# A change to a kernel

A Trainium2 kernel in Tile. Each change is traced through the code before it is run; then its result is given, and at the end why.

## The inputs

From the reference program:

~~~python
D_MODEL = 1024
BATCH = 1
SEQ = 512
DEPTH = 1
HEAD_DIM = 64
DILATED_GROUPS = ((128, 1), (512, 4), (2048, 16))
N_DIL = len(DILATED_GROUPS)
HEADS_PER_GROUP = 8
N_ATTN_HEADS = N_DIL * HEADS_PER_GROUP
ATTN_WIDTH = N_ATTN_HEADS * HEAD_DIM
ATTN_OUT_WIDTH = HEADS_PER_GROUP * HEAD_DIM
ATTN_BLOCK = 128
N_REL_BUCKETS = 32
REL_MAX_DISTANCE = 2048
D_INNER = 2 * D_MODEL
SSM_HEAD_DIM = 64
N_SSM_HEADS = D_INNER // SSM_HEAD_DIM
N_SSM_GROUPS = 4
HEADS_PER_SSM_GROUP = N_SSM_HEADS // N_SSM_GROUPS
D_STATE = 128
CONV_WIDTH = 4
SSD_CHUNK = 128
XBC_WIDTH = D_INNER + 2 * N_SSM_GROUPS * D_STATE
N_BRANCHES = 2
D_FF = -(-8 * D_MODEL // (3 * 256)) * 256
IN_PROJ_WIDTH = 3 * ATTN_WIDTH + D_INNER + XBC_WIDTH + N_SSM_HEADS + N_BRANCHES * D_MODEL
EPS = 1e-6
kernel_name = "hybrid_dilated_attn_ssd_gated_block"
_drawn_inputs = setup_inputs
def setup_inputs(seed: int = 0) -> dict:
    key = jax.random.key(seed)
    ks = jax.random.split(key, 20)
    f32 = jnp.float32
    nrm = lambda k, shape, scale: jax.random.normal(k, shape, f32) * scale
    dt0 = jnp.exp(jax.random.uniform(ks[5], (DEPTH, N_SSM_HEADS), f32, math.log(1e-3), math.log(1e-1)))
    return {
        "x": nrm(ks[0], (BATCH, SEQ, D_MODEL), 1.0),
        "norm1_w": 1.0 + nrm(ks[1], (DEPTH, D_MODEL), 0.02),
        "w_in": nrm(ks[2], (DEPTH, D_MODEL, IN_PROJ_WIDTH), D_MODEL ** -0.5),
        "conv_w": nrm(ks[3], (DEPTH, CONV_WIDTH, XBC_WIDTH), CONV_WIDTH ** -0.5),
        "conv_b": nrm(ks[4], (DEPTH, XBC_WIDTH), 0.02),
        "dt_bias": dt0 + jnp.log(-jnp.expm1(-dt0)),
        "a_log": jnp.log(jax.random.uniform(ks[6], (DEPTH, N_SSM_HEADS), f32, 1.0, 16.0)),
        "d_skip": 1.0 + nrm(ks[7], (DEPTH, N_SSM_HEADS), 0.1),
        "ssm_norm_w": 1.0 + nrm(ks[8], (DEPTH, D_INNER), 0.02),
        "w_attn_branch": nrm(ks[9], (DEPTH, ATTN_OUT_WIDTH, D_MODEL), ATTN_OUT_WIDTH ** -0.5),
        "w_ssm_branch": nrm(ks[10], (DEPTH, D_INNER, D_MODEL), D_INNER ** -0.5),
        "w_out": nrm(ks[11], (DEPTH, D_MODEL, D_MODEL), D_MODEL ** -0.5),
        "norm2_w": 1.0 + nrm(ks[12], (DEPTH, D_MODEL), 0.02),
        "w_ffn_in": nrm(ks[13], (DEPTH, D_MODEL, 2 * D_FF), D_MODEL ** -0.5),
        "w_ffn_out": nrm(ks[14], (DEPTH, D_FF, D_MODEL), D_FF ** -0.5),
        "rel_bias": nrm(ks[15], (N_REL_BUCKETS, N_ATTN_HEADS), 0.5),
        "final_norm_w": 1.0 + nrm(ks[16], (D_MODEL,), 0.02),
    }
def setup_inputs(seed=0):
    import zlib
    import numpy as np
    out = dict(_drawn_inputs(seed))
    spreads = {}
    factors = {'norm1_w': 3.174,
     'conv_b': 3.836,
     'ssm_norm_w': 5.367,
     'norm2_w': 4.333,
     'final_norm_w': 23.35,
     'd_skip': 41.698}
    for name, (base, spread) in spreads.items():
        noise = np.random.default_rng([zlib.crc32(name.encode()), seed]).standard_normal(out[name].shape)
        drawn = base * np.exp(spread * noise) if base else spread * noise
        out[name] = __import__('jax').numpy.asarray(drawn.astype(out[name].dtype))
    for name, factor in factors.items():
        out[name] = (out[name] * factor).astype(out[name].dtype)
    return out
~~~

## The kernel

This version passes the check below. Parts that the changes do not touch are left out, as marked.

~~~python
from contextlib import ExitStack
import numpy as np
import concourse.bass as bass
import concourse.tile as tile
from concourse import mybir
from concourse._compat import with_exitstack
F32 = mybir.dt.float32
F32R = mybir.dt.float32r
AF = mybir.ActivationFunctionType
ALU = mybir.AluOpType
P = 128
S = 512
D = 1024
KD = D // P
NCH = S // P
HEADS = 8
NSH = 32
NG = 4
DFF = 2816
NF = DFF // P
EPS = 1e-6
NEG = -1e30
WARM = 10
EARLY = 3
OUT_ORDER = (0, 4, 1, 5, 2, 6, 3, 7)
EARLY_Z = (1, 3, 5, 7, 8, 9, 10, 11, 13, 15)
EARLY_X = (0, 1)
PAIRED_Z = ((0, 2), (4, 6))
# ... lines 29 to 35 stand in the diff
OREL = (0, 383, 638)
NREL = 893
_c = 0
PRM = {}
for _n, _w in (("n1", 8), ("n2", 8), ("nf", 8), ("nsw", 16), ("cw", 96), ("cb", 24), ("dsk", 16), ("dtb", 32), ("alog", 32)):
    PRM[_n] = (_c, _c + _w)
    _c += _w
NPRM = _c
class Weights:
    def __init__(self, nc, pool, chunks, dma_ahead=2, split_ahead=1, added=()):
        self.nc, self.pool, self.chunks, self.added = nc, pool, chunks, added
        self.da, self.sa = dma_ahead, split_ahead
        self.i = self.loaded = self.split = 0
        self.raw, self.parts = {}, {}
    def pieces(self, i, kt):
        return [slice(k, k + 1) for k in range(kt)] if i == 0 else [slice(0, kt)]
    def load(self, ahead=None, between=None):
        while self.loaded < min(len(self.chunks), self.i + (self.da if ahead is None else ahead) + 1):
            i = self.loaded
            src = self.chunks[i]
            kt, n = src.shape[1:]
            t = self.pool.tile([P, KD * P], F32, tag="wraw", name=f"wraw{i}")[:, : kt * n]
            v = t.rearrange("p (k n) -> p k n", n=n)
            for ks in self.pieces(i, kt):
                self.nc.sync.dma_start(v[:, ks, :], src[:, ks, :])
                if between:
                    between.pop(0)()
            self.raw[i] = t
            self.loaded += 1
    def fill(self, ahead=None, between=None):
        self.load(ahead)
        while self.split < min(len(self.chunks), self.i + (self.sa if ahead is None else ahead) + 1):
            i = self.split
            kt, n = self.chunks[i].shape[1:]
            r = self.raw.pop(i)
# ... lines 71 to 76 left out
            for ks in self.pieces(i, kt) if i not in self.added else ():
# ... lines 78 to 80 left out
                if between:
                    between.pop(0)()
            self.parts[i] = tuple(t.rearrange("p (k n) -> p k n", n=n) for t in (hi, lo)) + (kt,)
            self.split += 1
    def next(self):
        self.fill()
        p = self.parts.pop(self.i)
        self.i += 1
        return p
class Pairs:
    def __init__(self, nc, wp, fw, pairs, depth=2):
        self.nc, self.wp, self.fw, self.pairs, self.depth = nc, wp, fw, pairs, depth
        self.raw, self.sums, self.left = {}, {}, {}
    def parts(self, pool, tag, name):
        return tuple(pool.tile([P, KD * P], F32R, tag=tag % n, name=f"{name}_{n}", bufs=3) for n in ("hi", "lo"))
    def load(self, n):
        if n >= len(self.pairs) or n in self.raw:
# ... lines 98 to 103 left out
        self.raw[n] = r1, r2
    def added(self, hi, lo, raw, src):
        act = self.nc.scalar
        act.activation(hi, raw, AF.Copy)
        act.activation(lo, hi.bitcast(F32), AF.Copy, scale=-1.0)
        self.nc.gpsimd.dma_start(lo.rearrange("p (k n) -> p k n", n=P), src, accum_op=ALU.add)
    def first(self, n, add=True):
# ... lines 111 to 113 left out
        if add:
            self.added(hi, lo, self.raw[n][0], self.pairs[n][0])
        else:
            self.nc.scalar.activation(hi, self.raw[n][0], AF.Copy)
            self.nc.vector.tensor_sub(lo, self.raw[n][0], hi)
# ... lines 119 to 126 left out
    def sums13(self, n):
        if n >= len(self.pairs) or (n, "s1") in self.left:
            return
        r1, r2 = self.raw[n]
# ... lines 131 to 134 left out
    def sums24(self, n):
        if n >= len(self.pairs):
            return
        r1, r2 = self.raw[n]
        t = self.fw.tile([P, KD * P], F32, tag="s24", name=f"s24_{n}")
        self.nc.vector.tensor_add(t[:, :S], self.sums.pop(n)[:, :S], r1[:, :S])
        self.nc.vector.tensor_add(t[:, S:], r1[:, S:], t[:, :S])
        self.split(n, t, ("s2", "s4"), "fS24")
    def last(self, n, add=True):
# ... lines 144 to 146 left out
        r = self.raw.pop(n)[1][:, S:]
# ... lines 148 to 154 left out
def trunk(ctx: ExitStack, tc: tile.TileContext, xT, w_in, w_v, w_dt, w_attn, w_ssm, w_out, w_fi, w_fo,
# ... lines 156 to 165 left out
    cst = ctx.enter_context(tc.tile_pool(name="cst", bufs=1))
    wp = ctx.enter_context(tc.tile_pool(name="wp", bufs=3))
    def shift(pool, name, size):
        nc.vector.memset(pool.tile([P, size // 4], F32, name=f"shift_{name}"), 0.0)
    shift(ctx.enter_context(tc.tile_pool(name="edge", bufs=1, side="right")), "edge", 320)
    psp = ctx.enter_context(tc.tile_pool(name="psp", bufs=5, space=bass.MemoryType.PSUM))
    drm = ctx.enter_context(tc.tile_pool(name="drm", bufs=1, space=bass.MemoryType.DRAM))
# ... lines 173 to 185 left out
    def advance(work):
        while work:
# ... lines 188 to 190 left out
            except StopIteration:
                work.pop(0)
# ... lines 193 to 204 left out
    def project(ps, rhs, first=True, last=True, w=None, fine=False):
# ... lines 206 to 215 left out
    def split(pool, src, tag, i, tags=None):
        hi = pool.tile([P, S], F32R, tag=f"{tag}h{i}", name=f"{tag}h{i}_{cnt[0]}")
        lo = pool.tile([P, S], F32R, tag=f"{tag}l{i}", name=f"{tag}l{i}_{cnt[0]}")
# ... lines 219 to 221 left out
    def square_sums(ps, sq, first, last):
        for tt in range(sq.shape[1] // P):
            mm(ps[:, tt * 64 : tt * 64 + 64], sq[:, tt * P : tt * P + P], ones[:, :64], start=first and tt == 0, stop=last)
# ... lines 225 to 231 left out
    def mean_pow(pool, parts, n, eps, tag):
        ps = bank()
        for i, sq in enumerate(parts):
            square_sums(ps, sq, i == 0, i == len(parts) - 1)
        return inv_root(pool, ps, parts[0].shape[1] // P, n, eps, tag)
    def spread(r):
        pb = bank()
        for tt in range(r.shape[1]):
            turn(pb[:, tt * P : tt * P + P], r[:, tt : tt + 1].to_broadcast([P, P]))
        return pb
    def rel_rows(pool):
        for g in range(3):
            n = LREL[g]
            oneh, rv = [pool.tile([P, S], F32, tag=f"rel{i}", name=f"rel{i}_{g}") for i in range(2)]
# ... lines 246 to 255 left out
        return v_d[g].rearrange("(i r) d -> i r d", r=4)
    def values(ps, g, c, rows, keep, at=None):
        h, l, kt = wst.next()
        for tt in range(NCH):
            for k in range(kt):
                xh, xl = [x[:, tt * P : tt * P + P] for x in rows[c * kt + k]]
                mm(ps[tt], xh, h[:, k, :], start=(c == 0 and k == 0), stop=False)
                mm(ps[tt], xh, l[:, k, :], start=False, stop=False)
                mm(ps[tt], xl, h[:, k, :], start=False, stop=(c == 3 and k == kt - 1))
            if c == 3:
                keep(tt)
            if at is not None:
                if (c, tt) in at:
                    at[c, tt]()
            elif tt % 2:
                hook(tt == 3)
    ssc_cm = tc.tile_pool(name="ssc", bufs=1, reuse_waits="tile")
    ssc = ssc_cm.__enter__()
    tri = ssc.tile([P, P], F32, name="tri")
    hct = ssc.tile([P, P], F32, name="hcw")
    hcw, r1c, hcn = hct[:, :96], hct[:, 96 : 96 + NCH], hct[:, 100:116]
    hcb = ssc.tile([P, 96], F32, name="hcb")[:, :24]
    relb = ssc.tile([33, 32], F32, name="relb")[:, :24]
    dt, la, nla, te, eE, steps_in = [ssc.tile([P, P], F32, name=n) for n in ("dt", "la", "nla", "te", "eE", "sin")]
    relw = [drm.tile([HEADS, LREL[g]], F32, name=f"relw{g}") for g in range(3)]
    la_d = drm.tile([NSH, S], F32, name="la_d")
    h1_d = drm.tile([P, KD, S], F32, name="h1_d")
    v_d = [drm.tile([S, S], F32, name=f"v_d{g}") for g in range(3)]
    v_t = [v.rearrange("(c p) d -> p c d", p=P) for v in v_d]
    qk_d = [drm.tile([P, 2, S], F32, name=f"qk_d{i}") for i in range(12)]
# ... lines 286 to 292 stand in the diff
    HS = S // 2
    B11, T1, B22, T3, T2, B21, T4, B12 = range(8)
    tw_cm = tc.tile_pool(name="tw", bufs=1, reuse_waits="tile", side="right")
    twp = tw_cm.__enter__()
    shift(twp, "tw", 320)
    TW = {T1: 0, T2: 1, T3: 2, T4: 3}
    tw = [tuple(twp.tile([P, 4, HS], F32R, name=f"tw{n}{p}") for n in "hl") for p in range(4)]
    shift(twp, "tw_end", 192)
    order = tc.manual_schedule(engines={mybir.EngineType.PE, mybir.EngineType.DVE, mybir.EngineType.Activation})
    order.__enter__()
    s1_cm = tc.tile_pool(name="s1", bufs=1, reuse_waits="tile")
    s1 = s1_cm.__enter__()
    xu = [tuple(s1.tile([P, S], F32R, name=f"xu{n}{k}") for n in "hl") for k in range(KD)]
    v01 = s1.tile([P, NCH, S], F32, name="v01")
    s0_cm = tc.tile_pool(name="s0", bufs=1, reuse_waits="tile")
    s0 = s0_cm.__enter__()
    if True:
        t128 = s0.tile([P, S], F32, name="t128")
        ssum = s0.tile([P, S], F32, name="ssum")
        col = s0.tile([P, 64], F32, name="col")[:, :32]
        wd = s0.tile([P, KD, 32], F32, name="wd")
        sid = s0.tile([P, 64], F32, name="sid")
        xt = [s0.tile([P, S], F32, name=f"x{k}") for k in range(KD)]
        rb1 = s0.tile([P, S], F32, name="rb1")
        def load_x(k):
            nc.sync.dma_start(xt[k], xT[k * P : (k + 1) * P, :])
        nc.scalar.dma_start(prm, prm_d)
        wst.load(0, [lambda: load_x(0), lambda: load_x(1)])
        for k in (2, 3):
            load_x(k)
        wst.load(1)
        for k in range(4, KD):
            load_x(k)
# ... lines 326 to 336 left out
        pv = [bank("mm") for _ in range(NCH)]
# ... lines 338 to 340 left out
        sqs = []
        def split_x(k):
# ... lines 343 to 350 left out
            sqs.append(q)
# ... lines 352 to 362 left out
        def column_sums():
            for k in range(KD):
                r = slice(32 * (k % 4), 32 * (k % 4) + 32)
                mm(pq[r, :], col, sqs[k], start=(k < 4), stop=(k >= 4))
# ... lines 367 to 383 left out
        xm = {}
        def normalised(ks):
            for k in ks:
                xm[k] = s0.tile([P, S], F32, tag="xm", name=f"xm{k}", bufs=4)
                ev.scalar_tensor_tensor(xm[k], xt[k], par("n1", k), rb1, op0=ALU.mult, op1=ALU.mult)
# ... lines 389 to 391 left out
                act.activation(hi, xm[k], AF.Copy)
                ev.tensor_sub(lo, xm[k], hi)
        def factors(p):
            f = s0.tile([P, 4, HS], F32, tag="tf", name=f"tf{p}", bufs=2)
            (b11, b12), (b21, b22) = [[xm[k][:, :HS], xm[k][:, HS:]] for k in (p, p + 4)]
# ... lines 397 to 407 left out
        at = {
# ... lines 409 to 418 left out
        for c in range(NCH):
            if c == 2:
                order.__exit__(None, None, None)
                order = tc.manual_schedule(engines={mybir.EngineType.PE})
                order.__enter__()
            values(pv, 0, c, xu, keep, at)
        holder = {}
        plan1 = _pair_plan()
        def first_pairs():
            s0_cm.__exit__(None, None, None)
            fw_cm = tc.tile_pool(name="fw1", bufs=1, reuse_waits="tile", side="right")
            holder["fw"] = fw_cm
            holder["fi"] = Pairs(nc, wp, fw_cm.__enter__(), [(w_in[a], w_in[b]) for a, b, _ in plan1], 3)
# ... lines 432 to 435 left out
        at = {
# ... lines 437 to 448 left out
        pv = [bank("mm") for _ in range(NCH)]
        for c in range(NCH):
            values(pv, 1, c, xu, keep1, at)
    order.__exit__(None, None, None)
    s1_cm.__exit__(None, None, None)
    fi = holder["fi"]
    pairs_cm = tc.tile_pool(name="p1", bufs=1, reuse_waits="tile")
    p1 = pairs_cm.__enter__()
# ... lines 457 to 473 left out
    def copied(pool, ps, tag, n, view=lambda ps: ps):
        t = pool.tile([P, HS], F32, tag=tag, name=f"{tag}_{n}_{cnt[0]}", bufs=2)
        ps = view(ps)
        out = t if len(ps.shape) == 2 else t.rearrange("p (r i) -> p r i", r=4)
# ... lines 478 to 527 left out
    def decay_rows():
# ... lines 529 to 532 left out
        gp.dma_start(la_d, laf)
# ... lines 534 to 539 left out
    def convolved(src, t, acc, th, out, negated=False):
        w = lambda i: hcn[:, (t - 20) * 4 + i : (t - 20) * 4 + i + 1] if negated else hcw[:, t * 4 + i : t * 4 + i + 1]
        act.activation(acc, src, AF.Identity, bias=hcb[:, t : t + 1], scale=w(3))
        for d in range(1, 4):
            ev.scalar_tensor_tensor(acc[:, d:], src[:, : S - d], w(3 - d), acc[:, d:], op0=ALU.mult, op1=ALU.add)
        act.activation(th, acc, AF.Tanh)
        ev.scalar_tensor_tensor(out, th, 1.0, acc, op0=ALU.add, op1=ALU.mult)
    def finished(n, i, src):
        kind, at = plan1[n][2]
        if kind == "qk":
            nc.sync.dma_start(qk_d[n][:, i], src)
        elif kind == "gate":
            act.activation(src, src, AF.Tanh, scale=-0.5 if i else 0.5)
            nc.sync.dma_start(gate_d[at[i]], src)
        elif kind == "z":
            th = p1.tile([P, S], F32, tag="cth", name=f"cth{n}_{i}", bufs=2)
            act.activation(th, src, AF.Tanh, scale=0.5)
            ev.scalar_tensor_tensor(th, th, -1.0 if i else 1.0, src, op0=ALU.add, op1=ALU.mult)
            nc.gpsimd.dma_start(zs_d[at[i]], th)
        else:
            acc, th = [p1.tile([P, S], F32, tag=a, name=f"{a}{n}_{i}", bufs=2) for a in ("cacc", "cth")]
            convolved(src, at + 4 * i, acc, th, th, i == 1)
            nc.gpsimd.dma_start(xf_d[at + 4 * i], th)
# ... lines 563 to 572 left out
    order.__enter__()
    before = None
    NP = len(fi.pairs)
    chain = softplus()
    for n in range(NP):
# ... lines 578 to 582 left out
        r, q, c1, c5 = heads.pop(n)
# ... lines 584 to 595 left out
        if before:
            finish1(*before)
        product(q, fi, factor, n, "s4", B22, False, True)
        ev.tensor_add(place(ga, n, 1), view_of(n)(q), u2)
        fi.load(n + 3)
        fi.sums24(n + 1)
        product(r, fi, factor, n, "s3", T3, False, False)
        gb = p1.tile([P, S], F32, tag="gb", name=f"gb{n}", bufs=3)
        ev.tensor_add(place(gb, n, 1), view_of(n)(r), c5)
        finished(n, 0, ga)
        before = n, r, gb
        if 3 <= n < 7:
            for _ in range(5):
                next(chain, None)
        elif n == 8:
            decays()
        elif n == 9:
            decay_rows()
        elif n > 9:
            next(rel, None)
        if n == NP - 1:
            wst = Weights(nc, wp, *_chunk_plan(w_in, w_v, w_attn, w_ssm, w_out))
            wst.fill(1)
    finish1(*before)
    order.__exit__(None, None, None)
    pairs_cm.__exit__(None, None, None)
    holder["fw"].__exit__(None, None, None)
    tw_cm.__exit__(None, None, None)
    halves = [slice(e * 64, e * 64 + 64) for e in range(2)]
    vs = {}
# ... lines 626 to 631 stand in the diff
        def skewed(g, h, w):
            row = relw[g][h : h + 1]
            return bass.AP(row.tensor, row.offset, [[1, P], [1, w]])
        def softmax_pair(hp, q, k):
            nat = lambda d: d.rearrange("(b p) e -> p b e", p=P)
            stp = lambda d: d.rearrange("(i r) e -> i r e", r=4)
            Ls, Ts = [], []
            m0 = tl([P, NCH, 2], "m0", f"m0_{hp}", 2)
            m1 = tl([P, NCH, 2], "m1", f"m1_{hp}", 2)
            for e in range(2):
                h = 2 * hp + e
                T0 = tl([P, 256], "T0", f"T0_{h}", 2)
                T1 = tl([P, 256], "T1", f"T1_{h}", 2)
                nc.sync.dma_start(T0, skewed(0, h, 256))
                nc.sync.dma_start(T1[:, :P], skewed(1, h, P))
                nc.sync.dma_start(T1[:, P:], skewed(2, h, P))
                Ts.append((T0, T1))
                Ls.append((tl([P, 896], "L0", f"L0_{h}", 4), tl([P, 1024], "L1", f"L1_{h}", 4)))
            for e in range(2):
                L0, T0 = Ls[e][0], Ts[e][0]
                pa, pb = bank(), bank()
                for b in range(4):
                    o = (pa[:, :P], pa[:, P:384], pb[:, :256], pb[:, 256:])[b]
                    qs, ks = slice(b * P, b * P + P), slice(max(b - 1, 0) * P, (b + 1) * P)
                    mm(o, q[0][:, e, qs], k[0][0][:, e, ks], start=(b in (0, 2)), stop=False)
                    mm(o, q[0][:, e, qs], k[0][1][:, e, ks], start=False)
                T0 = T0[:, ::-1]
                ttr(L0[:, :P], pa[:, :P], T0[:, P:], m0[:, 0, e : e + 1])
                ttr(L0[:, P:384], pa[:, P:384], T0, m0[:, 1, e : e + 1])
                ttr(L0[:, 384:640], pb[:, :256], T0, m0[:, 2, e : e + 1])
# ... lines 662 to 678 left out
            m0p = tl([P, NCH, 2], "m0p", f"m0p_{hp}", 2)
            m1n = tl([P, NCH, 2], "m1n", f"m1n_{hp}", 2)
# ... lines 681 to 683 left out
            nm0 = tl([P, NCH, 2], "nm0", f"nm0_{hp}", 2)
            nm1 = tl([P, NCH, 2], "nm1", f"nm1_{hp}", 2)
# ... lines 686 to 689 left out
            d0 = tl([P, NCH, 2], "d0", f"d0_{hp}", 2)
            d1 = tl([P, NCH, 2], "d1", f"d1_{hp}", 2)
# ... lines 692 to 699 left out
            d1n = tl([P, NCH, 2], "d1n", f"d1n_{hp}", 2)
# ... lines 701 to 703 left out
            for e in range(2):
                L0, L1 = Ls[e]
                P0 = tl([P, 896], "P0", f"P0_{hp}_{e}", 2)
                P1 = tl([P, 1024], "P1", f"P1_{hp}_{e}", 2)
# ... lines 708 to 710 left out
                        pt = bank()
                        for i in range(m):
                            turn(pt[:, i * P : i * P + P], src[:, (s + i) * P : (s + i + 1) * P])
                        if s == 0:
                            act.activation(dst[:, : m * P], pt[:, : m * P], AF.Copy)
                        else:
                            ev.tensor_copy(dst[:, s * P : (s + m) * P], pt[:, : m * P])
                PT.append((P0, P1))
                yield
            o0, o1 = bank(), bank()
            hc = [slice((2 * hp + e) * 64, (2 * hp + e + 1) * 64) for e in range(2)]
            for j in range(4):
                w = 256 if j < 3 else P
                for e in range(2):
                    mm(o0[halves[e], j * P : j * P + w], vt[0][:, j, hc[e]], PT[e][0][:, j * 256 : j * 256 + w], start=(j == 0))
            for r in range(4):
                for g in (1, 2):
                    for e in range(2):
                        mm(o1[halves[e], r * P : r * P + P], vt[g][:, r, hc[e]], PT[e][1][:, (2 * r + g - 1) * P : (2 * r + g) * P],
                           start=(r == 0 and g == 1))
            rd = tl([P, NCH, 2], "rd", f"rd_{hp}", 2)
            ev.tensor_add(rd, d0, d1n)
            ev.reciprocal(rd, rd)
            rdw = tl([P, NCH, P], "ot", f"rdw_{hp}", 2)
            gp.tensor_copy(rdw.rearrange("p b (e d) -> p b e d", e=2), rd.unsqueeze(3).to_broadcast([P, NCH, 2, 64]))
            pr = bank()
            for b in range(4):
                turn(pr[:, b * P : b * P + P], rdw[:, b])
            t = tl([P, S], "ot", f"ot{hp}", 2)
            act.activation(perm(t), regular(o1), AF.Copy)
# ... lines 741 to 747 stand in the diff
        raw, qs, ks = {}, {}, {}
        def load_heads(hp, groups=range(3)):
# ... lines 750 to 761 stand in the diff
                act.activation(q[a, e, :], rq[a, :], AF.Copy, scale=-0.125)
                ev.scalar_tensor_tensor(q[b, e, :], rq[a, :], -0.125, q[a, e, :].bitcast(F32), op0=ALU.mult, op1=ALU.subtract)
                act.activation(k[a, e, :], rk[a, :], AF.Copy)
                gp.tensor_copy(k[b, e, :], k[a, e, :])
                ev.tensor_sub(kz[0][a, e, :], rk[a, :], k[a, e, :])
            qs[hp], ks[hp] = [q], [(k, kz[0])]
        def class_heads(hp):
            if hp == 4:
                return
            for g in (1, 2):
                rq, rk = [raw.pop((hp, g, i)) for i in range(2)]
                qh, ql = [ap.tile([P, S], F32R, tag=f"q{g}{n}", name=f"q{g}{n}_{hp}") for n in "hl"]
                act.activation(qh, rq, AF.Copy, scale=-0.125)
                ev.scalar_tensor_tensor(ql, rq, -0.125, qh.bitcast(F32), op0=ALU.mult, op1=ALU.subtract)
                kh, kl = kz[g][:, 0], kz[g][:, 1]
                for e in range(2):
                    a = halves[e]
                    act.activation(kh[a, e, :], rk[a, :], AF.Copy)
                    ev.tensor_sub(kl[a, e, :], rk[a, :], kh[a, e, :])
                qs[hp].append((qh, ql))
                ks[hp].append((kh, kl))
            load_heads(hp + 1)
        def attention():
            pend = {}
            def step(hp):
                if hp < 4:
                    if hp not in pend:
                        pend[hp] = softmax_pair(hp, qs[hp], ks[hp])
                    next(pend[hp])
            class_heads(0)
            yield
            step(0)
            yield
            step(0)
            first_heads(1)
            yield
            yield
            step(0)
            yield
            for hp in range(4):
# ... lines 802 to 807 stand in the diff
                if hp < 3:
                    step(hp + 1)
                    yield
                step(hp)
                yield
                step(hp)
                if hp < 3:
                    first_heads(hp + 2)
                    yield
                    step(hp + 1)
                    yield
# ... lines 819 to 825 stand in the diff
                gp.memset((kz[g][halves[1 - e], :, e, :] if g else kz[g][halves[1 - e], e, :]).bitcast(F32), 0.0)
        first_heads(0)
        load_heads(0, (1, 2))
        nc.sync.dma_start(vt[0], v_t[0])
        nc.sync.dma_start(vt[1], by_class(1))
        pv = [bank("mm") for _ in range(NCH)]
        def stage2(tt):
            if tt % 2 == 0:
                vs[0] = tl([P, 2 * S], "P1", f"vs2_{tt}", 2)
            act.activation(vs[0][:, (tt % 2) * S : (tt % 2) * S + S], pv[tt], AF.Copy)
            if tt % 2:
                nc.sync.dma_start(v_t[2][:, tt - 1 : tt + 1, :], vs[0].rearrange("p (c d) -> p c d", c=2))
            if tt == 3:
                nc.sync.dma_start(vt[2], by_class(2))
        quick.append([attention()])
        for c in range(4):
            values(pv, 2, c, xn, stage2)
        for i, t in enumerate(EARLY_Z):
            ps = project(bank("mm"), xn)
            z = tl([P, S], "zs", f"ze{t}", 2)
            act.activation(z, ps, AF.Tanh, scale=0.5)
            if i < COPIED_Z:
                zc = tl([P, S], "zc", f"zc{t}", 1)
                act.activation(zc, ps, AF.Copy)
                ps = zc
            ev.scalar_tensor_tensor(z, z, 1.0, ps, op0=ALU.add, op1=ALU.mult)
            nc.sync.dma_start(zs_d[t], z)
# ... lines 853 to 873 stand in the diff
            xw = sp.tile([P, 3, 2, 64], F32, tag="xw", name=f"xw{t}", bufs=2)
            de = te.rearrange("p (c h) -> p c h", h=32)[:, 0:3, h0 : h0 + 2]
            ev.tensor_mul(xw, x_tm[:, 0:3, :].rearrange("p c (e d) -> p c e d", e=2), de.unsqueeze(3).to_broadcast([P, 3, 2, 64]))
            a = sp.tile([P, 2, S], F32, tag="a", name=f"a{t}", bufs=2)
            own = la.rearrange("p (c h) -> p h c", h=32)[:, h0 : h0 + 2]
            by_chunk = lambda t: t.rearrange("p e (c n) -> p e c n", n=P)
            ev.tensor_tensor(by_chunk(a), by_chunk(lab), own.unsqueeze(3).to_broadcast([P, 2, NCH, P]), ALU.min)
            for e in range(2):
                for c in range(NCH):
                    i = c * 32 + h0 + e
                    cs = slice(c * P, c * P + P)
                    act.activation(a[:, e, cs], a[:, e, cs], AF.Exp, bias=nla[:, i : i + 1])
            ev.tensor_mul(a, a, cbm.rearrange("p c n -> p (c n)").unsqueeze(1).to_broadcast([P, 2, S]))
            ce = sp.tile([P, 2, S - P], F32, tag="ce", name=f"ce{t}", bufs=2)
            act.activation(ce, lab[:, :, P:], AF.Exp)
            gp.tensor_mul(ce, ce, Cf[:, P:].unsqueeze(1).to_broadcast([P, 2, S - P]))
            yield
            pst = bank()
            for c in range(3):
                mm(pst[:, c * P : c * P + P], Bt[:, c, :], xw[:, c].rearrange("p e d -> p (e d)"), start=(c == 0))
            Sx = sp.tile([P, 3, P], F32, tag="S", name=f"S{t}", bufs=2)
            act.activation(Sx[:, 0, :], pst[:, :P], AF.Copy)
            for c in (1, 2):
                for e in range(2):
                    i = c * 32 + h0 + e
                    ev.scalar_tensor_tensor(Sx[:, c, e * 64 : e * 64 + 64], Sx[:, c - 1, e * 64 : e * 64 + 64], eE[:, i : i + 1],
                                            pst[:, c * P + e * 64 : c * P + e * 64 + 64], op0=ALU.mult, op1=ALU.add)
            yield
            py = bank()
            hr = [slice(e * 64, e * 64 + 64) for e in range(2)]
# ... lines 904 to 907 left out
            for c in range(1, NCH):
                for e, er in enumerate(hr):
                    mm(py[er, c * P : c * P + P], Sx[:, c - 1, er], ce[:, e, (c - 1) * P : c * P], start=False)
            y = sp.tile([P, S], F32, tag="yg", name=f"yg{t}", bufs=5)
            ev.scalar_tensor_tensor(y, xf.pop(t), par("dsk", t), py, op0=ALU.mult, op1=ALU.add)
            dump(f"y{t}", y)
            gp.tensor_mul(y, y, zs.pop(t))
            yg[t] = y
            if t % 4 == 0:
                yg[g, "s"] = sp.tile([P, S], F32, tag="sqs", name=f"sqs{g}", bufs=1)
                act.activation(yg[g, "s"], y, AF.Square)
            else:
                sq = sp.tile([P, S], F32, tag="sq", name=f"sq{t}", bufs=1)
                act.activation(sq, y, AF.Square)
                gp.tensor_add(yg[g, "s"], yg[g, "s"], sq)
# ... lines 923 to 925 left out
        def group_end(g):
            r = mean_pow(sp, [yg.pop((g, "s"))], 512, 4.0 * EPS, "gn")
            yield
            pb = spread(r)
            rb = sp.tile([P, S], F32, tag="gnb", name=f"gnb{g}")
            act.activation(rb, pb, AF.Copy)
            yield
            for t in range(4 * g, 4 * g + 4):
                y = yg.pop(t)
                ev.scalar_tensor_tensor(y, y, par("nsw", t), rb, op0=ALU.mult, op1=ALU.mult)
                dump(f"ssm{t}", y)
                cnt[0] += 1
                ssm[t] = split(holder["ssm"], y, "ssm", t % 8)
                if t % 2:
                    yield
        def first_half(j):
            ps = project(bank("mm"), [ssm[i] for i in range(8)])
            sbr[j] = sbrp.tile([P, S], F32, tag=f"sbr{j}", name=f"sbr{j}")
            act.activation(sbr[j], ps, AF.Copy)
        def transposed(src, tag, bufs, name, t=None):
            out = sp.tile([P, NCH, P], F32, tag=tag, name=name, bufs=bufs)
            def go():
                pt = bank()
                for c in range(NCH):
                    turn(pt[:, c * P : c * P + P], src[:, c * P : c * P + P])
                if t is None:
                    act.activation(out, pt.rearrange("p (c n) -> p c n", c=NCH), AF.Copy)
                else:
                    heads = lambda x: x.rearrange("p c (e d) -> p c e d", e=2)
                    steps = dt.rearrange("p (c h) -> p c h", h=32)[:, :, 2 * t : 2 * t + 2]
                    ev.tensor_mul(heads(out), heads(pt.rearrange("p (c n) -> p c n", c=NCH)),
                                  steps.unsqueeze(3).to_broadcast([P, NCH, 2, 64]))
            late.append(go)
            return out
        sbr_cm = tc.tile_pool(name="sbr", bufs=1, reuse_waits="tile", side="right")
        sbrp = sbr_cm.__enter__()
# ... lines 962 to 979 stand in the diff
            Bt = transposed(Bf, "Bt", 2, f"Bt{g}")
            cbm = sp.tile([P, NCH, P], F32, tag="cbm", name=f"cbm{g}", bufs=2)
            def scores(Bf=Bf, Cf=Cf, cbm=cbm):
                pc = bank()
                for c in range(NCH):
                    mm(pc[:, c * P : c * P + P], Bf[:, c * P : c * P + P], Cf[:, c * P : c * P + P], start=(c == 0))
                ev.tensor_mul(cbm, pc.rearrange("p (c n) -> p c n", c=NCH), tri.unsqueeze(1).to_broadcast([P, NCH, P]))
            late.append(scores)
            for p in range(4):
# ... lines 989 to 1006 stand in the diff
                else:
                    ps = project(bank("mm"), xn)
                    th = sp.tile([P, S], F32, tag="th", name=f"thz{t}", bufs=2)
                    act.activation(th, ps, AF.Tanh, scale=0.5)
                    ev.scalar_tensor_tensor(zs[t], th, 1.0, ps, op0=ALU.add, op1=ALU.mult)
# ... lines 1012 to 1018 stand in the diff
                    gated(j)
# ... lines 1020 to 1026 stand in the diff
            nc.sync.dma_start(gate_d[KD + j], t[:, 0])
            ev.scalar_tensor_tensor(sbr[j], t[:, 0], 1.0, sbr[j], op0=ALU.add, op1=ALU.mult)
# ... lines 1029 to 1034 stand in the diff
    merged = []
    for j in range(KD):
        t1 = mgp.tile([P, S], F32, tag="th", name=f"g1_{j}", bufs=2)
        nc.sync.dma_start(t1, gate_d[KD + j])
        ps = project(bank("mm"), [ssm[8 + i] for i in range(8)])
        ev.scalar_tensor_tensor(t1, t1, 1.0, ps, op0=ALU.add, op1=ALU.mult)
        ev.tensor_add(t1, t1, sbr[j])
        dump(f"mg{j}", t1)
        merged.append(split(mgp, t1, "mg", j))
    ssm_cm.__exit__(None, None, None)
    sbr_cm.__exit__(None, None, None)
    xn_cm.__exit__(None, None, None)
    fr_cm = tc.tile_pool(name="fr", bufs=1, reuse_waits="tile", side="right")
    fr = fr_cm.__enter__()
    shift(fr, "fr", 320)
    fw_cm = tc.tile_pool(name="fw", bufs=1, reuse_waits="tile", side="right")
    fwp = fw_cm.__enter__()
    tmp_cm = tc.tile_pool(name="h1", bufs=1, reuse_waits="tile", side="right")
    tmp = tmp_cm.__enter__()
    right = [tuple(fr.tile([P, 7, HS], F32R, name=f"fr{n}{p}") for n in "hl") for p in range(4)]
    fi = Pairs(nc, wp, fwp, [(w_fi[j], w_fi[NF + j]) for j in range(NF)])
    shift(fr, "end", 128)
    def rights(p, f, sl):
        hi, lo = right[p]
        act.activation(hi[:, sl, :], f[:, sl, :], AF.Copy)
        ev.tensor_sub(lo[:, sl, :], f[:, sl, :], hi[:, sl, :])
    ssq = None
    ff = None
    for i, j in enumerate(OUT_ORDER):
        t = tmp.tile([P, S], F32, tag="t", name=f"h1_{j}", bufs=2)
        nc.scalar.dma_start(t, xT[j * P : (j + 1) * P, :])
        ps = project(bank("mm"), merged)
        ev.scalar_tensor_tensor(t, ps, 0.5, t, op0=ALU.mult, op1=ALU.add)
# ... lines 1068 to 1084 left out
        sq = tmp.tile([P, S], F32, tag="sq", name=f"sq2_{j}", bufs=2)
        act.activation(sq, t, AF.Square)
        if i == 0:
            ssq = fr.tile([P, S], F32, name="ssq2")
            ev.tensor_copy(ssq, sq)
        else:
            ev.tensor_add(ssq, ssq, sq)
# ... lines 1092 to 1103 left out
    tmp_cm.__exit__(None, None, None)
    mg_cm.__exit__(None, None, None)
    fp = ctx.enter_context(tc.tile_pool(name="ffn", bufs=1, reuse_waits="tile"))
    rb2 = fp.tile([P, S], F32, name="rb2")
    rb2h = fp.tile([P, S], F32, name="rb2h")
    def second_norm():
        r = mean_pow(fr, [ssq], D, EPS, "n2")
        def rows():
            pb = spread(r)
            act.activation(rb2, pb, AF.Copy)
            act.activation(rb2h, pb, AF.Copy, scale=-0.5)
        late.append(rows)
# ... lines 1116 to 1130 left out
    order.__enter__()
    before = None
    out_w = Weights(nc, wp, _out_plan(w_fo))
    for n in range(NF):
# ... lines 1135 to 1141 left out
        r, q, c1, c5 = heads.pop(n)
# ... lines 1143 to 1163 left out
        th = fp.tile([P, S], F32, tag="fth", name=f"fth{n}", bufs=1)
        act.activation(th, g, AF.Tanh, scale=0.5)
# ... lines 1166 to 1168 left out
        ev.scalar_tensor_tensor(g, th, 1.0, g, op0=ALU.add, op1=ALU.mult)
        ev.tensor_mul(us[:, half[1]], us[:, half[1]], g[:, half[1]])
        before = n, r, g, us
    sums = [bank("mm") for _ in range(2)]
    wh, wl, kt = out_w.next()
    for k in range(kt):
        if k == 1:
            finish(*before)
            fw_cm.__exit__(None, None, None)
            fr_cm.__exit__(None, None, None)
            hp_ = ctx.enter_context(tc.tile_pool(name="ho", bufs=1, reuse_waits="tile", side="right"))
# ... lines 1180 to 1185 left out
    order.__exit__(None, None, None)
# ... lines 1187 to 1194 left out
    for j in range(KD - 1):
# ... lines 1196 to 1205 left out
        sq = fp.tile([P, S], F32, tag="fth", name=f"sq3_{j}", bufs=1)
        act.activation(sq, t, AF.Square)
        if j == 0:
            ssq = fp.tile([P, S], F32, tag="ssq", name="ssq3")
            gp.tensor_copy(ssq, sq)
        else:
            gp.tensor_add(ssq, ssq, sq)
        act.activation(t, t, AF.Copy, scale=par("nf", j))
    j = KD - 1
    parts = [out_w.next() for _ in range(0, NF, 8)]
    out_v = outT.rearrange("(j p) t -> p j t", p=P)
    def last_block(ps, cs, at):
        i = 0
        for h, l, kt in parts:
            for k in range(kt):
# ... lines 1221 to 1224 left out
                if i in at:
                    at[i]()
                i += 1
    def last_norm(hf, ps, pq):
        cs = slice(hf * HS, hf * HS + HS)
        t = h1[j]
        add = fp.tile([P, HS], F32, tag="c1", name=f"add{j}_{hf}", bufs=2)
        ev.tensor_mul(add, ps, rb2h[:, cs])
        ev.tensor_add(t[:, cs], t[:, cs], add)
        sq = fp.tile([P, HS], F32, tag="c5", name=f"sq4_{hf}", bufs=2)
        act.activation(sq, t[:, cs], AF.Square)
        yield
        square_sums(pq, sq, False, True)
# ... lines 1238 to 1252 left out
    with tc.manual_schedule(engines={mybir.EngineType.PE, mybir.EngineType.DVE, mybir.EngineType.Activation}):
        ps = [bank("mm") for _ in range(2)]
        pq = [bank() for _ in range(2)]
# ... lines 1256 to 1260 left out
        for _ in n1:
            pass
def _chunk_plan(w_in, w_v, w_attn, w_ssm, w_out):
    halves = []
    plan = [w_v[2, c] for c in range(4)] + [w_in[Z0 + t] for t in EARLY_Z] + [w_in[X0 + t] for t in EARLY_X]
    attention = len(plan)
    for t in range(4 * NG):
        plan += [w_in[i + t] for i, stored in ((X0, EARLY_X), (Z0, STORED_Z)) if t not in stored]
        plan += [w_attn[j] for j in ATTN_AT.get(t, ())]
# ... lines 1270 to 1275 left out
def _pair_plan():
    rest = [(B0 + g, C0 + g, ("bc", 16 + g)) for g in range(NG)] + [(Z0 + a, Z0 + b, ("z", (a, b))) for a, b in PAIRED_Z]
    gates = [(a, b, ("gate", (a - G0, b - G0))) for a, b in PAIRED_GATES]
    plan = [(Q0 + 4 * g + hp, K0 + 4 * g + hp, ("qk", None)) for hp in range(4) for g in range(3)]
# ... lines 1280 to 1307 left out
def _blocks(w):
    k, n = w.shape
# ... lines 1310 to 1346 left out
def kernel(**inputs):
# ... lines 1348 to 1351 left out
    args = [nc.dram_tensor(n, a.shape, F32, kind="ExternalInput").ap() for n, a in arrays.items()]
# ... lines 1353 to 1357 left out
~~~

## The check

Each version is built for the chip and then run in the instruction-level simulator with its race detector on. The run must end, and the outputs must be finite and agree with the reference within bounds. A version can fail by a data race, a semaphore race, a deadlock, NaN or inf, wrong values, a read of memory that it has not written, or a refusal by the build. The simulator fills memory that was never written with NaN and refuses most reads of bytes that still belong to an earlier tile. Tile gives a tile its slot at its first write; tiles of one tag take their slots in the order in which the code first writes them, while other ready work may be reordered; a deadlock over slots is found when the kernel is built.

## Change 1, to the kernel above

~~~diff
--- before.py
+++ after.py
@@ -29,7 +29,7 @@
 STORED_Z = EARLY_Z + tuple(t for p in PAIRED_Z for t in p)
 COPIED_Z = 4
 HALF_AT = {11: range(KD)}
-ATTN_AT = {2: (0, 1), 3: (2, 3), 4: (4, 5), 5: (6, 7)}
+ATTN_AT = {3: (0,), 4: (1, 2), 5: (3, 4), 6: (5, 6), 7: (7,)}
 Q0, K0, Z0, X0, B0, C0, G0 = 0, 12, 24, 40, 56, 60, 64
 PAIRED_GATES = tuple((G0 + j, G0 + j + 1) for j in range(0, KD, 2))
 LREL = (383, 255, 255)
@@ -286,7 +286,7 @@
     gate_d = {j: drm.tile([P, S], F32, name=f"gate_d{j}") for j in range(2 * KD)}
     ga_d = [drm.tile([P, S], F32, name=f"ga_d{j}") for j in range(KD)]
     zs_d = {t: drm.tile([P, S], F32, name=f"zs_d{t}") for t in STORED_Z}
-    xf_d = {t: drm.tile([P, S], F32, name=f"xf_d{t}") for t in EARLY_X + tuple(range(16, 24))}
+    xf_d = {t: drm.tile([P, S], F32, name=f"xf_d{t}") for t in range(16, 24)}
     attn_d = [drm.tile([P, S], F32, name=f"attn_d{i}") for i in range(4)]
     xn_cm = tc.tile_pool(name="xn", bufs=1, reuse_waits="tile", side="right")
     xnp = xn_cm.__enter__()
@@ -626,6 +626,20 @@
     mscr = [drm.tile([S, 2], F32, name=f"mscr{i}") for i in range(4)]
     nscr = [drm.tile([S, 2], F32, name=f"nscr{i}") for i in range(4)]
     dscr = [drm.tile([S, 2], F32, name=f"dscr{i}") for i in range(4)]
+    both_cm = tc.tile_pool(name="both", bufs=1, reuse_waits="tile")
+    both = both_cm.__enter__()
+    RAW = {(0, 0): "Cf0", (0, 1): "Cf1", (1, 0): "xf0", (1, 1): "xf1", (2, 0): "xf2", (2, 1): "Bf"}
+    bc, labs, xf = {}, {}, {}
+    def load_bc(g):
+        bc[g] = [both.tile([P, S], F32, tag=n, name=f"{n}_{g}") for n in ("Bf", f"Cf{g % 2}")]
+        for i in range(2):
+            nc.sync.dma_start(bc[g][i], xf_d[16 + g + 4 * i])
+    def rows(t):
+        labs[t] = both.tile([P, 2, S], F32, tag=f"lab{t % 2}", name=f"lab_{t}")
+        nc.sync.dma_start(labs[t], la_d[2 * t : 2 * t + 2, :].partition_broadcast(P))
+    def new_x(t):
+        xf[t] = both.tile([P, S], F32, tag=f"xf{t % 3}", name=f"xf_{t}")
+        return xf[t]
     with tc.tile_pool(name="ap", bufs=1, reuse_waits="tile") as ap:
         def tl(shape, tag, name, bufs):
             return ap.tile(shape, F32, tag=tag, name=name, bufs=bufs)
@@ -741,7 +755,7 @@
             ev.tensor_add(t, t, o0)
             ev.tensor_mul(t, t, pr)
             dump(f"attn{hp}", t)
-            (nc.sync if hp < 3 else nc.gpsimd).dma_start(attn_d[hp], t)
+            nc.sync.dma_start(attn_d[hp], t)
             yield
         def ttr(out, ps, T, m):
             ev.tensor_tensor_reduce(out, ps, T, 1.0, -3.0e38, op0=ALU.add, op1=ALU.max, accum_out=m)
@@ -750,12 +764,13 @@
             if hp < 4:
                 for g in groups:
                     for i in range(2):
-                        raw[hp, g, i] = tl([P, S], f"r{g}{i}", f"r{g}{i}_{hp}", 1)
+                        raw[hp, g, i] = both.tile([P, S], F32, tag=RAW[g, i], name=f"r{g}{i}_{hp}")
                         nc.sync.dma_start(raw[hp, g, i], qk_d[3 * hp + g][:, i])
         def first_heads(hp):
             if hp == 4:
                 return
-            q, k = [ap.tile([P, 2, S], F32R, tag=f"{n}0", name=f"{n}0_{hp}", bufs=1) for n in "qk"]
+            q = ap.tile([P, 2, S], F32R, tag="q0", name=f"q0_{hp}")
+            k = both.tile([P, 2, S], F32R, tag="lab1", name=f"k0_{hp}")
             rq, rk = [raw.pop((hp, 0, i)) for i in range(2)]
             for e in range(2):
                 a, b = halves[e], halves[1 - e]
@@ -802,6 +817,10 @@
                 if hp < 3:
                     step(hp + 1)
                     yield
+                else:
+                    load_bc(0)
+                    for t in EARLY_X[:2]:
+                        rows(t)
                 class_heads(hp + 1)
                 step(hp)
                 yield
@@ -819,7 +838,7 @@
         vt = [tl([P, NCH, S], f"vt{g}", f"vt{g}", 1) for g in range(3)]
         shift(ap, "ap", 512)
         kz = {g: tl([P, 2, 2, S], f"k{g}", f"k{g}", 1).bitcast(F32R) for g in (1, 2)}
-        kz[0] = tl([P, 2, S], "k0l", "k0l", 1).bitcast(F32R)
+        kz[0] = both.tile([P, 2, S], F32, tag="lab0", name="k0l").bitcast(F32R)
         load_heads(0, (0,))
         for g in (0, 1, 2):
             for e in range(2):
@@ -853,21 +872,16 @@
         for t in EARLY_X:
             ps = project(bank("mm"), xn)
             acc, th = [tl([P, S], "zs", f"{a}{t}", 2) for a in ("xacc", "xth")]
-            convolved(ps, t, acc, th, th)
-            nc.sync.dma_start(xf_d[t], th)
+            convolved(ps, t, acc, th, new_x(t))
         drain()
         del quick[:]
     sbr = [None] * KD
     ssm = [None] * 16
     with tc.tile_pool(name="sp", bufs=1, reuse_waits="tile") as sp:
         yg = {}
-        zs, xf, xm = {}, {}, {}
-        for tag, shape, bufs in (("yg", [P, S], 5), ("sqs", [P, S], 1), ("sq", [P, S], 1), ("S", [P, 3, P], 2), ("ce", [P, 2, S - P], 2)):
+        zs, xm = {}, {}
+        for tag, shape, bufs in (("yg", [P, S], 5), ("sqs", [P, S], 1), ("sq", [P, S], 1), ("S", [P, 3, P], 2), ("ce", [P, 2, S - P], 2), ("xw", [P, 3, 2, 64], 2)):
             sp.tile(shape, F32, tag=tag, name=f"{tag}_first", bufs=bufs)
-        def rows(t):
-            lab = sp.tile([P, 2, S], F32, tag="lab", name=f"lab{t}", bufs=2)
-            nc.sync.dma_start(lab, la_d[2 * t : 2 * t + 2, :].partition_broadcast(P))
-            return lab
         def pair(t, g, Bt, Cf, cbm, lab):
             h0 = 2 * t
             x_tm = xm.pop(t)
@@ -962,18 +976,12 @@
         ssm_cm = tc.tile_pool(name="ssm", bufs=1, reuse_waits="tile", side="right")
         holder["ssm"] = ssm_cm.__enter__()
         quick += [[], []]
-        bc = {}
-        def load_bc(g):
-            bc[g] = [sp.tile([P, S], F32, tag=n, name=f"{n}{g}", bufs=b) for n, b in (("Bf", 1), ("Cf", 2))]
-            for i in range(2):
-                nc.sync.dma_start(bc[g][i], xf_d[16 + g + 4 * i])
         def gated(j):
             g = sbrp.tile([P, S], F32, tag=f"sbr{j}", name=f"ga{j}")
             nc.sync.dma_start(g, gate_d[j])
             ps = project(bank("mm"), attn)
             ev.scalar_tensor_tensor(g, g, 1.0, ps, op0=ALU.add, op1=ALU.mult)
             nc.sync.dma_start(ga_d[j], g)
-        load_bc(0)
         attn = []
         for g in range(NG):
             Bf, Cf = bc.pop(g)
@@ -989,18 +997,18 @@
                 t = 4 * g + p
                 if p == 2 and g < 3:
                     load_bc(g + 1)
-                xf[t] = sp.tile([P, S], F32, tag="xf", name=f"xf{t}", bufs=3)
                 if t in EARLY_X:
-                    nc.sync.dma_start(xf[t], xf_d[t])
                     for _ in range(4):
                         hook(False)
                 else:
                     ps = project(bank("mm"), xn, fine=t in STORED_Z)
                     acc, th = [sp.tile([P, S], F32, tag=a, name=f"{a}{t}", bufs=2) for a in ("acc", "th")]
-                    convolved(ps, t, acc, th, xf[t])
+                    convolved(ps, t, acc, th, new_x(t))
                 dump(f"xf{t}", xf[t])
                 xm[t] = transposed(xf[t], "xm", 3, f"xtm{t}", t)
-                lab = rows(t)
+                if t not in labs:
+                    rows(t)
+                lab = labs.pop(t)
                 zs[t] = sp.tile([P, S], F32, tag="zs", name=f"zs{t}", bufs=3)
                 if t in STORED_Z:
                     nc.sync.dma_start(zs[t], zs_d[t])
@@ -1012,7 +1020,7 @@
                 quick[0].append(pair(t, g, Bt, Cf, cbm, lab))
                 if t == 1:
                     for i in range(4):
-                        at = sp.tile([P, S], F32, tag="sq", name=f"at{i}", bufs=1)
+                        at = sp.tile([P, S], F32, tag="yg", name=f"at{i}", bufs=5)
                         nc.sync.dma_start(at, attn_d[i])
                         attn.append(split(holder["ssm"], at, "ssm", 4 + i))
                 for j in ATTN_AT.get(t, ()):
@@ -1020,7 +1028,7 @@
                 for j in HALF_AT.get(t, ()):
                     first_half(j)
         for j in range(KD):
-            t = sp.tile([P, 2, S], F32, tag="lab", name=f"gt_{j}", bufs=2)
+            t = both.tile([P, 2, S], F32, tag=f"lab{j % 2}", name=f"gt_{j}")
             nc.sync.dma_start(t[:, 1], ga_d[j])
             ps = project(bank("mm"), xn)
             act.activation(t[:, 0], ps, AF.Tanh, scale=0.5)
@@ -1029,6 +1037,7 @@
             ev.tensor_add(sbr[j], sbr[j], t[:, 1])
         drain()
         del quick[:]
+    both_cm.__exit__(None, None, None)
     ssc_cm.__exit__(None, None, None)
     mg_cm = tc.tile_pool(name="mg", bufs=1, reuse_waits="tile")
     mgp = mg_cm.__enter__()
~~~

### Trace

1. Hunks in order.
- `ATTN_AT`: gated(0..7) moves from t=2..5 to t=3..7.
- `xf_d`: the DRAM entries for t=0,1 are dropped.
- New pool `both` (left side, bufs=1), with tags Bf, Cf0, Cf1, xf0..2, lab0 and lab1, plus `load_bc`, `rows` and `new_x`.
- The attn_d[3] store moves from gpsimd to sync.
- The raw q/k loads move to `RAW` tags, k0_{hp} to lab1 and k0l to lab0.
- In attention, iteration hp=3 gains load_bc(0), rows(0) and rows(1).
- EARLY_X writes its result straight into `new_x(t)`.
- In `sp`, the lab, Bf, Cf and xf tiles leave and an `xw_first` declaration is added.
- The `at` tiles go from tag sq (1) to yg (5), and gt_j goes to lab{j%2}.
- `both` is closed before `ssc`.

2. Consistency of the weight stream. `_chunk_plan` appends `w_attn[j] for j in ATTN_AT.get(t, ())` after the X and Z chunks of the same t. The loop calls `gated(j)` at the same place, so for t=4 the order is X4, w_attn[1], w_attn[2] in both (Z4 is stored). Each of 0..7 occurs once. Lines 1270 to 1275 are left out, but the printed plan follows the constant.

3. Life of the attn operands. `split(holder["ssm"], at, "ssm", 4 + i)` occupies ssm h/l 4..7. The next writers of these tags are `split(..., t % 8)` for t=4..7 in group_end(1). Could group_end(1) be emitted while gated(7) still has matmuls to emit? pair(7) is appended just before gated(7). It has at least two printed yields before y7 exists, and group_end yields twice more before its splits. So four or more resumes are needed after pair(7) is queued. The call `fine=t in STORED_Z`, next to four `hook(False)` calls for a skipped projection, suggests four hooks in a fine project and fewer in a plain one. gated(7) is plain. group_end(0) writes tags 0..3 only. first_half at t=11 still follows every gated. The body of project is left out, but nothing printed shows a collision.

4. Space. `both` holds six [P,S] fp32 tiles (12 KiB) and two [P,2,S] tiles (8 KiB), 20 KiB per partition. From `ap` leave six raw tiles (12 KiB), k0 (4 KiB) and k0l (4 KiB), also 20. From `sp` leave lab (8), Bf (2), Cf (4) and xf (6), again 20. Both peaks are unchanged. The left stack opens ssc, both, ap, then sp after ap, and closes sp, both, ssc. It nests properly.

5. Tags Cf0, Cf1, Bf and xf0..2 during attention. Resumes: five yields come before the loop. Each iteration with hp<3 has six: after step(hp+1), step(hp), step(hp+1), step(hp), first_heads, step(hp+1).
- hp=0: class_heads(0) pops raw (0,1,*) and (0,2,*) and loads hp 1. First_heads(0) had already popped (0,0,*).
- hp=1, middle: class_heads(2) loads raw for hp 3 after popping groups 1 and 2 of hp 2. Group 0 of hp 2 was popped by first_heads(2) in iteration 0.
- hp=3, last: first_heads(3) ran in iteration 1 and class_heads(3) in iteration 2, so every raw tile has been read. load_bc(0) then takes Bf and Cf0. load_bc(1), at t=2, takes Cf1. No old reader is emitted after a new writer.

6. Tags lab0 and lab1. Does softmax_pair(3) still read k0_3 or k0l when rows(0) and rows(1) are written? Its step 1 holds the L0 matmuls with `k[0][0]` and `k[0][1]`. That step runs at the start of iteration 2, because `step(hp + 1)` precedes class_heads(3). Steps 2 and 3 also run in iteration 2. Some yields lie in lines left out, but ks[3] receives its class entries only after step 1, which agrees with the local scores being in step 1. Iteration 3 then writes lab_0 and lab_1 after these reads. k0_{hp} was a one-slot tile before too: k0_1 is written by first_heads(1), after step(0) has issued its reads. The persistent zero halves of k0l are kept, as no other lab0 tile is written before iteration 3. Sizes match: 2*512*4 = 4096 bytes each.

7. xf0 against `new_x(0)`. This is the most serious question. If the generator had not emitted load_heads(3) and class_heads(3) before xf_0's first write, the raw (3,1,0) tile would queue behind xf_0, which is only read by pair(0) after the drain. Count: class_heads(3) falls in resume 5+12+2 = 19. `values` over four c gives 4*2 = 8 hooks. Ten EARLY_Z projects and the project of t=0 follow before `new_x(0)`. Even one hook per project gives 8+11 = 19. Two hooks give 30, past the roughly 26 resumes of all attention. The project and hook bodies are left out, so the count rests on at least one advance per project.

8. New operands. In `convolved(ps, t, acc, th, new_x(t))` the final scalar_tensor_tensor reads th and acc and writes an SBUF fp32 tile, which is a legal VectorE form. It writes the whole [P,S], so the transposes and `xf.pop(t)` read written bytes. bc[0] and labs[0], labs[1] are filled in attention, which `drain()` completes at the latest. `if t not in labs: rows(t)` covers 2..15. The names xf, bc and labs are dicts in trunk, seen by pair and by the generator. No printed user of xf_d[0] or xf_d[1] remains: `finished` writes 16+g and 20+g, and those are in range(16, 24).

9. Rotation in the steady phase. xf{t%3} gives xf_3 the slot of xf_0; lab{t%2} gives lab_2 that of lab_0. This is the FIFO order of the former bufs=3 and bufs=2. At the end lab_15 is in lab1, gt_0 takes lab0 after lab_14, and gt_1 takes lab1. Cf_2 follows Cf_0 as with two buffers. The slots form no new cycle.

10. `at` in yg. At t=1 at most y0 can already be in the tag, so at0..at3 fit in five slots. Each is read by its split at once. y1 may then wait for at0, whose readers need only the DMA and the ssm slots 4..7, first used here. Later four y of a group plus one fit, as before. xw_first repeats the shape and bufs=2 of the real xw.

11. attn_d[3] on sync. The Trainium skill's DMA page says two DMAs on one queue are not ordered and that the completion semaphore must be waited on. The `at3` load reads attn_d[3] through the same DRAM tile, so the tracked dependency supplies that wait. The producer t is an SBUF tile that needs no later sync load, so head-of-line waiting does not close a loop.

12. Weighing. No certain fault was found. The riskiest new access is xf_0 in the slot of the raw q tile of hp 3. It is closed by `raw.pop((hp, g, i))` in class_heads(3), emitted by about resume 19, with the left-out hook rate as the remaining doubt. If that failed and `load_heads(3)` too came after `xf_0`'s first write, a slot deadlock would come first. The forecast is a pass.

Verdict before the run: it passes the check (chance of passing: 83 in 100).

### Result

The version passed the check.

## Why change 1 passed

A near version produced NaN or inf:

~~~text
NonfiniteError: xf_d0_146 has 65536 nan elements, 100%
~~~

From that version to this one:

~~~diff
--- before.py
+++ after.py
@@ -287,5 +287,5 @@
     ga_d = [drm.tile([P, S], F32, name=f"ga_d{j}") for j in range(KD)]
     zs_d = {t: drm.tile([P, S], F32, name=f"zs_d{t}") for t in STORED_Z}
-    xf_d = {t: drm.tile([P, S], F32, name=f"xf_d{t}") for t in EARLY_X + tuple(range(16, 24))}
+    xf_d = {t: drm.tile([P, S], F32, name=f"xf_d{t}") for t in range(16, 24)}
     attn_d = [drm.tile([P, S], F32, name=f"attn_d{i}") for i in range(4)]
     xn_cm = tc.tile_pool(name="xn", bufs=1, reuse_waits="tile", side="right")
@@ -638,8 +638,7 @@
         labs[t] = both.tile([P, 2, S], F32, tag=f"lab{t % 2}", name=f"lab_{t}")
         nc.sync.dma_start(labs[t], la_d[2 * t : 2 * t + 2, :].partition_broadcast(P))
-    def load_x(t):
+    def new_x(t):
         xf[t] = both.tile([P, S], F32, tag=f"xf{t % 3}", name=f"xf_{t}")
-        if t in EARLY_X:
-            nc.sync.dma_start(xf[t], xf_d[t])
+        return xf[t]
     with tc.tile_pool(name="ap", bufs=1, reuse_waits="tile") as ap:
         def tl(shape, tag, name, bufs):
@@ -821,6 +820,5 @@
                 else:
                     load_bc(0)
-                    for t in EARLY_X:
-                        load_x(t)
+                    for t in EARLY_X[:2]:
                         rows(t)
                 class_heads(hp + 1)
@@ -875,6 +873,5 @@
             ps = project(bank("mm"), xn)
             acc, th = [tl([P, S], "zs", f"{a}{t}", 2) for a in ("xacc", "xth")]
-            convolved(ps, t, acc, th, th)
-            nc.sync.dma_start(xf_d[t], th)
+            convolved(ps, t, acc, th, new_x(t))
         drain()
         del quick[:]
@@ -1001,6 +998,4 @@
                 if p == 2 and g < 3:
                     load_bc(g + 1)
-                if t not in xf:
-                    load_x(t)
                 if t in EARLY_X:
                     for _ in range(4):
@@ -1009,5 +1004,5 @@
                     ps = project(bank("mm"), xn, fine=t in STORED_Z)
                     acc, th = [sp.tile([P, S], F32, tag=a, name=f"{a}{t}", bufs=2) for a in ("acc", "th")]
-                    convolved(ps, t, acc, th, xf[t])
+                    convolved(ps, t, acc, th, new_x(t))
                 dump(f"xf{t}", xf[t])
                 xm[t] = transposed(xf[t], "xm", 3, f"xtm{t}", t)
~~~

The easiest place to break was when the early x values reach `both`. The near version called `load_x(t)` in the `else:` branch of the last attention round, which issued `nc.sync.dma_start(xf[t], xf_d[t])`. The attention generator is advanced by hooks during `values` and the projections. The store `nc.sync.dma_start(xf_d[t], th)` came only in the later `for t in EARLY_X` loop.

The code therefore issued the load before its store. A dependency tracked in code order cannot make a read wait for a write that comes later. The message fits exactly: `xf_d0_146` has 65536 NaN elements, 100%, which is 128 × 512, the whole DRAM tile for t=0, not yet written when it was read. The rule is that of the check: memory never written holds NaN.

Here `convolved(ps, t, acc, th, new_x(t))` writes the SBUF tile directly, and `xf_d` has no entry for 0 or 1. What the last round still prefetches was stored earlier: `xf_d[16]` and `xf_d[20]` by `finished`, and `la_d` by `gp.dma_start(la_d, laf)`.

The slot of `xf_0` is safe too. Its earlier holder, the raw q tile of group 1 for hp 3, is popped by `class_heads(3)` one round before that branch.

On a chip. No chip run of this version is shown, and a pass in the simulator leaves that open.

The trace in hindsight. The forecast was right. Step 8 decided it: the final operation writes the whole tile, and no printed user of `xf_d[0]` or `xf_d[1]` remains. One detail of step 7 is too narrow: `xf_0` is read not by pair(0) alone but also by the transposes of `transposed(xf[t], ...)`, likewise after the drain, so its argument stands. Step 7 rested on the left-out bodies of `project` and `hook`; its counts of 19 and 26 recount correctly. The near message likely settles that doubt: the load in the last round, resume 24, came before the t=0 store, and no hook stands between `new_x(0)` and the place of that store, so `class_heads(3)` at resume 19 was earlier still. Step 3 also rested on left-out hook counts; the pass shows no collision there. Step 8 did not spell out who fills `la_d` before `rows(0)`; `decay_rows` does.

To carry over. When a load is hoisted into a generator advanced by hooks, find the point in code order where the generator reaches it and check that the store of the same DRAM tile is already issued. If it is not, the load reads unwritten memory, while writing the SBUF tile directly removes the question.
